# A change to a kernel

A Trainium2 kernel in Tile. Each change is traced through the code before it is run; then its result is given, and at the end why.

## The inputs

From the reference program:

~~~python
D_MODEL = 2048
BATCH = 1
SEQ = 256
DEPTH = 1
POOL_WIDTH = D_MODEL // 2
POOL_WINDOWS = (2, 4, 8, 16)
N_POOL_GROUPS = len(POOL_WINDOWS)
POOL_GROUP = POOL_WIDTH // N_POOL_GROUPS
N_Q_HEADS = 16
N_KV_HEADS = 4
GROUP = N_Q_HEADS // N_KV_HEADS
HEAD_DIM = D_MODEL // N_Q_HEADS
NSA_WIDTH = N_Q_HEADS * HEAD_DIM
KV_WIDTH = N_KV_HEADS * HEAD_DIM
CMP_BLOCK = 32
CMP_STRIDE = 16
CMP_HIDDEN = 2 * HEAD_DIM
SEL_BLOCK = 64
N_SEL = 16
WINDOW = 512
Q_BLOCK = 128
ROPE_THETA = 10000.0
EPS = 1e-6
NEG = -1e30
FORCE = 1e6
N_BRANCHES = 2
IN_SPLITS = (POOL_WIDTH, POOL_WIDTH, NSA_WIDTH, KV_WIDTH, KV_WIDTH, KV_WIDTH, KV_WIDTH,
             KV_WIDTH, KV_WIDTH, NSA_WIDTH, 3 * N_Q_HEADS)
D_IN = sum(IN_SPLITS)
HEAD_DIM_2 = 128
N_HEADS_A = D_MODEL // 256
N_KV_A = max(1, N_HEADS_A // 4)
N_HEADS_B = D_MODEL // 256
GRID_W = 64
NA_ROWS = 8
NA_COLS = 16
ROPE_AXIS_DIM = HEAD_DIM_2 // 2
D_FF = -(-(8 * D_MODEL) // (3 * 256)) * 256
NORM_EPS = 1e-6
def setup_inputs(seed=0):
    out = dict(first_inputs(seed))
    for name, value in second_inputs(seed + 1).items():
        if name != "x":
            out[name + "_2"] = value
    return out
def setup_inputs(seed=0):
    import zlib
    import numpy as np
    out = dict(_drawn_inputs(seed))
    spreads = {}
    factors = {'cmp_pe_k': 8.0,
     'cmp_w1_k': 3.286,
     'cmp_w2_k': 3.148,
     'cmp_pe_v': 7.384,
     'b_merge': 8.0,
     'b_ada_2': 3.214,
     'norm1_w_2': 8.0,
     'q_norm_w_2': 8.0,
     'k_norm_w_2': 8.0,
     'nat_rpb_2': 8.0,
     'norm2_w_2': 3.652}
    for name, (base, spread) in spreads.items():
        noise = np.random.default_rng([zlib.crc32(name.encode()), seed]).standard_normal(out[name].shape)
        drawn = base * np.exp(spread * noise) if base else spread * noise
        out[name] = __import__('jax').numpy.asarray(drawn.astype(out[name].dtype))
    for name, factor in factors.items():
        out[name] = (out[name] * factor).astype(out[name].dtype)
    return out
~~~

## The kernel

This version passes the check below. Parts that the changes do not touch are left out, as marked.

~~~python
from collections import deque
from contextlib import ExitStack
import numpy as np
import concourse.bass as bass
import concourse.tile as tile
from concourse import mybir
from concourse._compat import with_exitstack
F32 = mybir.dt.float32
F32R = mybir.dt.float32r
AF = mybir.ActivationFunctionType
ALU = mybir.AluOpType
AX = mybir.AxisListType
PSUM = bass.MemoryType.PSUM
D = 2048
S = 256
KD = D // 128
D_FF = 5632
FF_PARTS = ((0, 16), (16, 16), (32, 12))
EPS = 1e-6
SCALE = 128.0 ** -0.5
NEG = -1e30
WINDOWS = (2, 4, 8, 16)
COLS = {}
_n = 0
for _name, _w in (("norm_w", 16), ("fin_w", 16), ("pool_scale", 8), ("b_merge", 32), ("c", 16),
                  ("b_ada", 96), ("norm1", 16), ("norm2", 16), ("fin2", 16), ("qn", 1), ("kn", 1),
                  ("rowmask", 8), ("cmadd", 32), ("cm01", 32), ("cosc", 16), ("sinc", 16),
                  ("pe_k", 32), ("pe_v", 32), ("prec", 64)):
    COLS[_name] = (_n, _w)
    _n += _w
NCOLS = _n
TABS = {"ident": (0, 128), "causal": (128, 256), "cos": (384, 256), "sin": (640, 256),
        "cos2": (896, 256), "sin2": (1152, 256)}
NTABS = 1408
HI_BUFS = 4
LO_BUFS = 3
ST_BUFS = 3
class Job:
    def __init__(self, src, units, width=2048, kind="w"):
        self.src = src
        self.units = units
        self.width = width
        self.kind = kind
        self.before = None
        self.after = {}
        self.st = None
@with_exitstack
def two_block_kernel(ctx: ExitStack, tc: tile.TileContext, A, out: bass.AP):
    nc = tc.nc
    const = ctx.enter_context(tc.tile_pool(name="const", bufs=1))
    arena = ctx.enter_context(tc.tile_pool(name="arena", bufs=1))
    wts = ctx.enter_context(tc.tile_pool(name="wts", bufs=1))
    work = ctx.enter_context(tc.tile_pool(name="work", bufs=1))
    psum = ctx.enter_context(tc.tile_pool(name="psum", bufs=1, space=PSUM))
    ctx.enter_context(tc.manual_schedule())
    V, ACT, PE, SP = nc.vector, nc.scalar, nc.tensor, nc.sync
    XW = S + 2
    def big(name, dtype=F32, shape=(128, KD, S)):
        return arena.tile(list(shape), dtype, tag="L16", name=name, bufs=7)
    def quarter(name):
        return arena.tile([128, 4, S], F32, tag="S4", name=name, bufs=4)
    def t1(name="t1"):
        return work.tile([128, S], F32, tag="t1", name=name, bufs=7)
    def sml(w, name="sml"):
        return work.tile([128, w], F32, tag="sml", name=name, bufs=16, padded_shape=[128, 16])
    def p_mm(name="mm"):
        return psum.tile([128, 512], F32, tag="mm", name=name, bufs=3)
    def p_sc(name="sc"):
        return psum.tile([128, 512], F32, tag="sc", name=name, bufs=2)
    def p_tp(name="tp"):
        return psum.tile([128, 512], F32, tag="tp", name=name, bufs=2)
    def p_pv(name="pv"):
        return psum.tile([128, 512], F32, tag="pv", name=name, bufs=1)
    def tt(o, a, b, op):
        V.tensor_tensor(o, a, b, op)
    def mul(o, a, b):
        V.tensor_tensor(o, a, b, ALU.mult)
    def add(o, a, b):
        V.tensor_tensor(o, a, b, ALU.add)
    dq = []
    def flush():
        for fn in dq:
            fn()
        dq.clear()
    def split_to(hi, lo, src, wait=True):
        ACT.activation(hi, src, AF.Copy)
        def f():
            V.tensor_tensor(lo, src, hi.bitcast(F32), ALU.subtract)
        if wait:
            dq.append(f)
        else:
            f()
    cols = const.tile([128, NCOLS], F32, name="cols")
    tabs = const.tile([128, NTABS], F32, name="tabs")
    xt = big("xt")
    ACT.dma_start(cols, A["cols"])
    ACT.dma_start(tabs, A["tabs"])
    def col(name, i=0, n=1):
        o, _ = COLS[name]
        return cols[:, o + i:o + i + n]
    def tab(name):
        o, w = TABS[name]
        return tabs[:, o:o + w]
    ident = tab("ident")
    ones = const.tile([128, 128], F32, name="ones")
    V.memset(ones, 1.0)
    eps = const.tile([128, 1], F32, name="eps")
    V.memset(eps, EPS)
    mod = const.tile([128, 96], F32, name="mod")
    cact = const.tile([128, 16], F32, name="cact")
    a1 = const.tile([128, 16], F32, name="a1")
    af = const.tile([128, 16], F32, name="af")
    def modc(j, k=None):
        return mod[:, j * 16:(j + 1) * 16] if k is None else mod[:, j * 16 + k:j * 16 + k + 1]
# ... lines 115 to 118 left out
    def later(fn, wait=1):
        bg.append((clock[0] + wait, fn))
    def push_item(stages, wait=2):
        items.append((clock[0] + wait, stages))
    def tick():
        clock[0] += 1
        due = [e for e in bg if e[0] <= clock[0]]
        for e in due:
            bg.remove(e)
            e[1]()
        if not items and not any(x is not None for x in pipe):
            return
        new = items.popleft()[1] if items and items[0][0] <= clock[0] else None
        pipe.insert(0, new)
        for age in range(len(pipe) - 1, -1, -1):
            it = pipe[age]
            if it is not None:
                it[age]()
                if age == len(it) - 1:
                    pipe[age] = None
        while pipe and pipe[-1] is None:
            pipe.pop()
    def drain():
        while bg or items or any(x is not None for x in pipe):
            tick()
    def ws(src, K, order, rhs, post):
        tiles = [(n, k) for n in order for k in range(K)]
        st = {}
        def unit(part):
            def f(hi, lo):
                for j, (n, k) in enumerate(part):
                    if k == 0:
                        st[n] = p_sc() if R["wait"] and n >= 3 and K == KD and order[0] == 0 and len(order) == 8 else p_mm()
                    xh, xl = rhs(n, k)
                    ps = st[n][:, :xh.shape[-1]]
                    wh, wl = hi[:, j * 128:(j + 1) * 128], lo[:, j * 128:(j + 1) * 128]
                    PE.matmul(ps, wh, xh, start=(k == 0), stop=False)
                    PE.matmul(ps, wh, xl, start=False, stop=False)
                    PE.matmul(ps, wl, xh, start=False, stop=(k == K - 1))
                    if k == K - 1:
                        st.pop(n)
                        post(n, ps)
            return f
        jobs = []
        assert len(tiles) % 16 == 0
        for i in range(0, len(tiles), 16):
            jobs.append(Job(src[i // 16], [unit(tiles[i:i + 8]), unit(tiles[i + 8:i + 16])]))
        return jobs
    def astat(src, N, lhs, post, K=KD, width=2048):
        kc = width // N
        st = {}
        def unit(ks):
            def f(hi, lo):
                for j, k in enumerate(ks):
                    if k == 0:
                        st[0], st[1] = p_mm(), p_mm()
                    xh, xl = lhs(k)
                    wh, wl = hi[:, j * N:(j + 1) * N], lo[:, j * N:(j + 1) * N]
                    for t in range(2):
                        sl = slice(t * 128, (t + 1) * 128)
                        ps = st[t][:, :N]
                        PE.matmul(ps, xh[:, sl], wh, start=(k == 0), stop=False)
                        PE.matmul(ps, xl[:, sl], wh, start=False, stop=False)
                        PE.matmul(ps, xh[:, sl], wl, start=False, stop=(k == K - 1))
                    if k == K - 1:
                        for t in range(2):
                            post(t, st.pop(t)[:, :N])
            return f
        jobs = []
        for i in range(0, K, kc):
            ks = list(range(i, i + kc))
            jobs.append(Job(src[i // kc], [unit(ks[:kc // 2]), unit(ks[kc // 2:])], width=width))
        return jobs
    ada_jobs = deque()
    ada_acc = {}
    def ada_reduce(p):
# ... lines 195 to 208 left out
    for _p in range(12):
        for _k in range(8):
            src = A["ada"][_k * 256:(_k + 1) * 256, _p * 1024:(_p + 1) * 1024]
            j = Job(src.rearrange("(a p) n -> p a n", p=128), None, kind="ada")
            j.p, j.k = _p, _k
            ada_jobs.append(j)
    def load(j):
        j.st = wts.tile([128, 2048], F32, tag="stage", name="stage", bufs=ST_BUFS)
        dst = j.st[:, :j.width]
        if j.kind == "ada":
            dst = dst.rearrange("p (a n) -> p a n", a=2)
        SP.dma_start(dst, j.src)
    def ada_step(j):
        if j.k == 0:
            ada_reduce(j.p - 1)()
            ada_acc[j.p] = work.tile([128, 1024], F32, tag="ada", name="ada", bufs=1)
# ... lines 225 to 234 left out
    class Stream:
        def __init__(self):
            self.jobs = []
            self.units = []
            self.n_load = 0
            self.n_hi = 0
            self.n_lo = 0
            self.n_mm = 0
            self.hl = {}
        def add(self, jobs):
            for j in jobs:
                i = len(self.jobs)
                self.jobs.append(j)
                if j.kind == "ada":
                    self.units.append((j, 0, True))
                else:
                    self.units += [(j, 0, False), (j, 1, True)]
        def hi_one(self):
            j, half, last = self.units[self.n_hi]
            if j.kind == "w":
                h = j.width // 2
                hi = wts.tile([128, 1024], F32R, tag="hi", name="hi", bufs=HI_BUFS)[:, :h]
                ACT.activation(hi, j.st[:, half * h:(half + 1) * h], AF.Copy)
                self.hl[self.n_hi] = hi
            self.n_hi += 1
        def lo_one(self):
# ... lines 261 to 263 left out
            if j.kind == "w":
                h = j.width // 2
                hi = self.hl[self.n_lo]
                lo = wts.tile([128, 1024], F32R, tag="lo", name="lo", bufs=LO_BUFS)[:, :h]
# ... lines 268 to 271 left out
            self.n_lo += 1
            if last and self.n_load < len(self.jobs):
                load(self.jobs[self.n_load])
                self.n_load += 1
        def ahead(self, a, b):
            return sum(1 for u in range(a, b) if self.units[u][0].kind == "w")
        def step(self):
            u = self.n_mm
            j, half, last = self.units[u]
            loaded = lambda v: self.units[v][0].st is not None
            while self.n_lo < len(self.units) and self.ahead(u, self.n_lo) < LO_BUFS:
                self.lo_one()
            while (self.n_hi < len(self.units) and self.ahead(u, self.n_hi) < HI_BUFS
                   and loaded(self.n_hi)):
                self.hi_one()
            flush()
            hl = self.hl.pop(u, None)
            self.n_mm += 1
            if j.kind == "ada":
                return
            if half == 0 and j.before is not None:
                j.before()
            j.units[half](*hl)
# ... lines 295 to 298 left out
        def run(self):
            while self.n_mm < len(self.units):
                self.step()
            flush()
    stream = Stream()
    def rope(ps, dst, cos, sin):
        a, b = t1("rs"), t1("rc")
        mul(a[0:64], ps[64:128], sin[64:128])
        mul(a[64:128], ps[0:64], sin[0:64])
        mul(b, ps, cos)
        add(dst, a, b)
    def sums(acc, m):
        flush()
        ps = p_pv("sums")
        for j in range(m):
            for t in range(2):
                PE.matmul(ps[:, 2 * j + t:2 * j + t + 1], acc[:, j, t * 128:(t + 1) * 128],
                          ones[:, 0:1], start=True, stop=True)
        return ps
    def rstd_of(src, n):
        r = sml(n, "rstd")
        ACT.activation(r, src, AF.Sqrt, bias=eps, scale=1.0 / D)
        V.reciprocal(r, r)
        return r
    def diag(rcol):
        dg = t1("dg")
        for t in range(2):
            V.tensor_scalar(dg[:, t * 128:(t + 1) * 128], ident, rcol[:, t:t + 1], None, op0=ALU.mult)
        return dg
    def spread(dg, name, keep=True):
        ps = p_pv("spread")
        PE.matmul(ps[:, :S], ones, dg, start=True, stop=True)
        if not keep:
            return ps[:, :S]
        bc = work.tile([128, S], F32, tag=name, name=name, bufs=4 if name == "gm" else 1)
        ACT.activation(bc, ps[:, :S], AF.Copy)
        return bc
    def fresh(ps):
        t = t1("dfr")
        c = sml(1, "dfc")
        V.tensor_copy(c, ps[:, S:S + 1])
        mul(t, ps[:, :S], R["bc"])
        return t, c
    R = {"wait": False}
    held = []
    def hold(post):
        def f(n, ps):
            if R["wait"]:
                held.append((post, n, ps))
            else:
                post(n, ps)
        return f
    def release():
        R["wait"] = False
        for post, n, ps in held:
            post(n, ps)
        held.clear()
    h_hi, h_lo = R["h"] = big("h_hi", F32R), big("h_lo", F32R)
    def rhs_h(n, k):
        return R["h"][0][:, k], R["h"][1][:, k]
    pool_a = big("pool_a", F32, (128, 4096))
    U = pool_a[:, 0:8 * 272].rearrange("p (n t) -> p n t", n=8)
# ... lines 361 to 363 left out
    graw = big("graw", F32, (128, 8, S))
    nc.gpsimd.memset(pool_a, 0.0)
    def post_up(n, ps):
        mul(U[:, n, 16:], ps, R["bc"])
# ... lines 368 to 381 left out
    def post_gp(n, ps):
        mul(graw[:, n], ps, R["bc"])
        if n == 7:
            ACT.activation(graw, graw, AF.Silu)
    def post_mix(n, ps):
        y = t1("y")
        V.scalar_tensor_tensor(y, ps, col("pool_scale", n), graw[:, n], op0=ALU.mult, op1=ALU.mult)
        split_to(R["y"][:, 0, n], R["y"][:, 1, n], y)
    def alloc_y():
        R["y"] = big("ypool", F32R, (128, 2, 8, S))
        R["part"] = big("part")
    gm = {}
    def post_m0(n, ps):
        a, b = t1("gmr"), work.tile([128, S], F32, tag="gm", name="gm", bufs=4)
        mul(a, ps, R["bc"])
        ACT.activation(b, a, AF.Sigmoid, bias=col("b_merge", n))
        gm[n] = b
    def post_po(n, ps):
        mul(R["part"][:, n], ps, gm.pop(n))
    def alloc_kv():
        kv = big("kv", F32, (128, 4, 1024))
        R["ks"] = kv[:, 0].rearrange("p (h t) -> p h t", h=4)
        R["kw"] = kv[:, 1].rearrange("p (h t) -> p h t", h=4)
        R["vs"] = kv[:, 2].rearrange("p (t n) -> p t n", t=2)
        R["vw"] = kv[:, 3].rearrange("p (t n) -> p t n", t=2)
        R["kraw"] = quarter("kraw")
        R["vraw"] = quarter("vraw")
        R["w2c"] = quarter("w2c")[:, 0:2].rearrange("p a (b e) -> p (a b) e", e=128)
        SP.dma_start(R["w2c"], A["w2c"])
    def kb_build(raw, pe):
        kbf = big("kbf", F32, (128, 4096))[:, :1920].rearrange("p (l h n) -> p l h n", l=32, h=4)
        kb = big("kb", F32R, (128, 2, 2048))
        nc.gpsimd.memset(kb[:, :, 1920:].bitcast(F32), 0.0)
        rv = raw.rearrange("p h (n b) -> p h n b", b=16)
        for h in range(4):
# ... lines 417 to 423 left out
    def post_kv(n, ps):
        if n < 4:
            mul(R["kraw"][:, n], ps, R["bc"])
            if n == 3:
                R["kbk"] = kb_build(R["kraw"], col("pe_k", 0, 32))
        elif n < 8:
            mul(R["vraw"][:, n - 4], ps, R["bc"])
        elif n < 12:
            rope(ps, R["ks"][:, n - 8], tab("cos"), tab("sin"))
        else:
            rope(ps, R["kw"][:, n - 12], tab("cos"), tab("sin"))
    def post_v(dst):
        def f(t, ps):
            ACT.activation(R[dst][:, t], ps, AF.Copy, scale=R["rcol"][:, t:t + 1])
        return f
    gates = const.tile([128, 2, 16, 3], F32, name="gates")
    def post_gb(n, ps):
        gt = t1("gt")
        ACT.activation(gt, ps, AF.Copy)
        def f():
            tp = p_tp("gtt").rearrange("p (b k) -> p b k", b=4)
            for t in range(2):
                PE.transpose(tp[:, t], gt[:, t * 128:(t + 1) * 128], ident)
                ACT.activation(gates[:, t], tp[:, t, :48].rearrange("p (h c) -> p h c", c=3),
                               AF.Sigmoid, scale=R["rcol"][:, t:t + 1])
        later(f, 3)
    hdn = const.tile([128, 2, 2, 4, 16], F32, name="hdn")
    nc.gpsimd.memset(hdn, 0.0)
    kcT = const.tile([128, 4, 16], F32, name="kcT")
    vrep = const.tile([128, 4, 128], F32, name="vrep")
# ... lines 454 to 474 left out
    def cmp_t(c, ht):
        tp = p_tp("hdt").rearrange("p (f k) -> p f k", f=4)
        for f2 in range(2):
            PE.transpose(tp[:, f2], ht[:, f2 * 128:(f2 + 1) * 128], ident)
            V.tensor_copy(hdn[:, c, f2, :, 0:15],
                          tp[:, f2, 0:60].rearrange("p (h n) -> p h n", h=4))
        later(cmp_k if c == 0 else cmp_v, 2)
    def cmp_k():
        ps = p_pv("kc")
        for f2 in range(2):
            PE.matmul(ps[:, :64], R["w2c"][:, f2], hdn[:, 0, f2].rearrange("p h n -> p (h n)"),
# ... lines 486 to 495 left out
    def cmp_v():
        hrep = quarter("hrep").rearrange("p (f g) (r c) -> p f (g r) c", f=2, c=128)
        for f2 in range(2):
            for g in range(4):
                V.tensor_copy(hrep[:, f2, g].rearrange("p (r n) -> p r n", n=16),
                              hdn[:, 1, f2, g][:, None, :].to_broadcast([128, 8, 16]))
        ps = p_pv("vc")
        for g in range(4):
            for f2 in range(2):
                PE.matmul(ps[:, g * 128:(g + 1) * 128], hrep[:, f2, g], R["w2c"][:, 2 + f2],
                          start=(f2 == 0), stop=(f2 == 1))
        ACT.activation(vrep, ps.rearrange("p (g e) -> p g e", g=4), AF.Copy)
# ... lines 508 to 521 left out
    def push_group(g):
# ... lines 523 to 539 left out
        def c_n():
            e = pc["e"]
            s = sml(8, "smc")
            V.tensor_reduce(s, e, axis=AX.X, op=ALU.add)
            V.reciprocal(s, s)
            mul(s.rearrange("p (t h) -> p t h", t=2), s.rearrange("p (t h) -> p t h", t=2),
                gates[:, :, g * 4:g * 4 + 4, 0])
            mul(e, e, s[:, :, None].to_broadcast([128, 8, 16]))
            m1 = col("cm01", 0, 32).rearrange("p (t n) -> p t n", t=2)
            for t in range(2):
                mul(e[:, t * 4:t * 4 + 4], e[:, t * 4:t * 4 + 4],
                    m1[:, t][:, None, :].to_broadcast([128, 4, 16]))
        def c_t():
            tp = p_tp("tpc")
            PE.transpose(tp[:, :128], pc["e"].rearrange("p a n -> p (a n)"), ident)
            pc["T"] = work.tile([128, 128], F32, tag="pcT", name="pcT", bufs=2)
            ACT.activation(pc["T"], tp[:, :128], AF.Copy)
# ... lines 557 to 560 left out
    def item1(g, hh, t, pc):
# ... lines 562 to 564 left out
        def s():
# ... lines 566 to 569 left out
            sm = work.tile([128, 2, S], F32, tag="sm", name="sm", bufs=2)
# ... lines 571 to 580 left out
        def nrm():
            sm, ss = st["sm"], st["ss"]
            V.reciprocal(ss, ss)
            mul(ss, ss, gates[:, t, h, 1:3])
            for b in range(2):
                ACT.activation(sm[:, b, :n], sm[:, b, :n], AF.Copy, scale=ss[:, b:b + 1])
        def tr():
            tp = p_tp().rearrange("p (b k) -> p b k", b=4)
            nb = 2 * (t + 1)
            for b in range(2):
                for kt in range(t + 1):
                    PE.transpose(tp[:, b * (t + 1) + kt], st["sm"][:, b, kt * 128:(kt + 1) * 128], ident)
            pT = work.tile([128, 4, 128], F32, tag="pT", name="pT", bufs=1)
            ACT.activation(pT[:, :nb], tp[:, :nb], AF.Copy)
            st["pT"] = pT
            pcm = work.tile([128, 128], F32, tag="pcm", name="pcm", bufs=1)
            V.tensor_scalar(pcm, pc["T"], col("rowmask", t * 4 + hh), None, op0=ALU.mult)
            st["pcm"] = pcm
        def pv():
            o = p_pv()[:, :128]
            PE.matmul(o, vrep[:, g], st["pcm"], start=True, stop=False)
            for b, vv in enumerate(("vs", "vw")):
                for kt in range(t + 1):
                    PE.matmul(o, R[vv][:, kt, g * 128:(g + 1) * 128], st["pT"][:, b * (t + 1) + kt],
                              start=False, stop=(b == 1 and kt == t))
            of = t1("of")[:, :128]
            sl = slice(t * 128, (t + 1) * 128)
# ... lines 608 to 612 left out
    def post_m1(n, ps):
        if n == 0:
            R["gm1"] = big("gm1")
        mul(R["gm1"][:, n], ps, R["bc"])
    def gate1(n):
        gm[n] = work.tile([128, S], F32, tag="gm", name="gm", bufs=4)
        ACT.activation(gm[n], R["gm1"][:, n], AF.Sigmoid, bias=col("b_merge", 16 + n))
    def post_no(n, ps):
        if n == 0:
            R["m_hi"], R["m_lo"] = big("m_hi", F32R), big("m_lo", F32R)
            gate1(0)
        if n < KD - 1:
            gate1(n + 1)
        b = gm.pop(n)
        mul(b, ps, b)
        add(b, b, R["part"][:, n])
        split_to(R["m_hi"][:, n], R["m_lo"][:, n], b)
    def load_xres():
        drain()
        R["xres"] = big("xres")
    def xres_part(i):
        def f():
            SP.dma_start(R["xres"][:, 4 * i:4 * i + 4], A["xT"][:, 4 * i:4 * i + 4])
        return f
    def prep_x1():
        R["x"] = big("x1")
        R["acc"] = work.tile([128, 2, S], F32, tag="pT", name="acc", bufs=1)
        V.scalar_tensor_tensor(a1, modc(1), 1.0, col("norm1", 0, 16), op0=ALU.add, op1=ALU.mult)
        mul(af, a1, col("fin_w", 0, 16))
        prep_xa(modc(0))
    def prep_xa(sh):
        R["xa"] = big("xa_hi", F32R, (128, KD, XW)), big("xa_lo", F32R, (128, KD, XW))
        sh3 = sh[:, :, None]
        split_to(R["xa"][0][:, :, S:S + 1], R["xa"][1][:, :, S:S + 1], sh3, False)
        for t in R["xa"]:
            ACT.activation(t[:, :, S + 1:S + 2], sh3, AF.Copy, scale=0.0)
    def xa_split(n, x, acol):
        hi, lo = R["xa"]
        ACT.activation(hi[:, n, :S], x, AF.Copy, scale=acol)
        dq.append(lambda: V.scalar_tensor_tensor(lo[:, n, :S], x, acol, hi[:, n, :S].bitcast(F32),
                                                 op0=ALU.mult, op1=ALU.subtract))
    def rhs_xa(k):
        return R["xa"][0][:, k], R["xa"][1][:, k]
    def sq_acc(n, x, scaled):
        acc = R["acc"]
        dst = acc if n == 0 else work.tile([128, 2, S], F32, tag="sm", name="sq", bufs=2)
        m = 2 if scaled else 1
        ACT.activation(dst[:, 0], x, AF.Square)
        if scaled:
            ACT.activation(dst[:, 1], x, AF.Square, scale=col("fin_w", n))
        if n:
            dq.append(lambda: add(acc[:, :m], acc[:, :m], dst[:, :m]))
    def post_wo(n, ps):
        add(R["x"][:, n], ps, R["xres"][:, n])
        xa_split(n, R["x"][:, n], af[:, n:n + 1])
        sq_acc(n, R["x"][:, n], True)
    up_gp = ws(A["wp"], KD, range(8), rhs_h, hold(post_up)) + ws(A["wp"][8:], KD, range(8), rhs_h, post_gp)
    def rhs_mix(n, k):
        g = n // 2
        return pooled[:, 0, 2 * g + k], pooled[:, 1, 2 * g + k]
    mix = ws(A["wmix"], 2, range(8), rhs_mix, post_mix)
    mix[0].before = alloc_y
    def rhs_y(n, k):
        return R["y"][:, 0, k], R["y"][:, 1, k]
    m0 = ws(A["wm0"], KD, range(16), rhs_h, post_m0)
    po = ws(A["wpo"], 8, range(16), rhs_y, post_po)
    mpo = []
    for i in range(8):
        mpo += [m0[2 * i], m0[2 * i + 1], po[i]]
    kvj = ws(A["wkv"], KD, range(16), rhs_h, post_kv)
    kvj[0].before = alloc_kv
    def lhs_h(k):
        return rhs_h(0, k)
    vj = astat(A["wv"], 512, lhs_h, post_v("vs")) + astat(A["wv"][4:], 512, lhs_h, post_v("vw"))
    gbj = ws(A["wgb"], KD, range(1), rhs_h, post_gb)
    ckj = cmp_jobs(A["wc"], 0, "kbk")
    cvj = cmp_jobs(A["wc"][4:], 1, "kbv")
    def build_kbv():
        R["kbv"] = kb_build(R["vraw"], col("pe_v", 0, 32))
    gbj[0].before = build_kbv
    qg = ws(A["wqg"], KD, range(32), rhs_h, post_qg)
    m1 = ws(A["wm1"], KD, range(16), rhs_h, post_m1)
    qgm = qg[:8]
    for g in range(1, 4):
        qgm += qg[8 * g:8 * g + 8] + m1[2 * g - 2:2 * g]
    qgm += m1[6:]
    def rhs_o(n, k):
        return R["o_hi"][:, k], R["o_lo"][:, k]
    def rhs_m(n, k):
        return R["m_hi"][:, k], R["m_lo"][:, k]
    no = ws(A["wno"], KD, range(16), rhs_o, post_no)
    no[0].before = load_xres
    for i in range(4):
        no[2 + 3 * i].before = xres_part(i)
    wo = ws(A["wo"], KD, range(16), rhs_m, post_wo)
    wo[0].before = prep_x1
    def mixed(jobs, every, n_max):
        res, n = [], 0
        for i, j in enumerate(jobs):
            res.append(j)
            if (i + 1) % every == 0 and n < n_max and ada_jobs:
                res.append(ada_jobs.popleft())
                n += 1
        return res
    stream.add(up_gp[:4])
    kc = kvj[:8]
    for i in range(4):
        kc += [kvj[8 + i], ckj[i]]
    kc += vj[:4] + gbj
    for i in range(4):
        kc += [kvj[12 + i], cvj[i]]
    kc += vj[4:]
    stream.add(up_gp[4:6])
    stream.add(mixed(up_gp[6:] + mix + mpo, 2, 96))
    stream.add(mixed(kc, 7, 96))
    stream.add(mixed(qgm, 4, 96))
    stream.add(mixed(no + wo, 5, 96))
    ms = const.tile([128, 8, 2], F32, name="ms")
    scq = const.tile([128, 8, 2], F32, name="scq")
    nscq = const.tile([128, 8, 2], F32, name="nscq")
    B = {}
    def stats_block2():
        ps = sums(R["acc"], 2)
        r1 = rstd_of(ps[:, 0:2], 2)
        rr = sml(2, "rr")
        mul(rr, r1, r1)
        mul(rr, rr, ps[:, 2:4])
        r2 = rstd_of(rr, 2)
        mul(rr, r1, r2)
        B["dg"] = diag(rr), diag(r1)
    def new_h(acols, sh, jobs):
        t = {}
        def piece(ks):
            def f():
                if ks[0] == 0:
                    R["h"] = big("h_hi", F32R), big("h_lo", F32R)
                hh, hl = R["h"]
                for k in ks:
                    if k < KD:
                        t[k] = t1("hx")
                        V.scalar_tensor_tensor(t[k], R["x"][:, k], acols[:, k:k + 1], R["bc"],
                                               op0=ALU.mult, op1=ALU.mult)
                        ACT.activation(hh[:, k], t[k], AF.Identity, bias=modc(sh, k))
                    if k >= 2:
                        V.scalar_tensor_tensor(hl[:, k - 2], t[k - 2], modc(sh, k - 2),
                                               hh[:, k - 2].bitcast(F32), op0=ALU.add, op1=ALU.subtract)
            return f
        cuts = [0, 3, 5, 7, 9, 11, 13, 15, 18]
        for i in range(8):
            jobs[i // 2].after[i % 2] = piece(range(cuts[i], cuts[i + 1]))
    def start_block2():
        drain()
        R["wait"] = True
        for nm, w in (("k", "kn"), ("q", "qn")):
            for c in ("cos2", "sin2"):
                R[c + nm] = tab(c if nm == "q" else c[:3])
                ACT.activation(R[c + nm], tab(c), AF.Copy, scale=col(w))
        kvb = big("kvb", F32, (128, 4096))
        B["kb"] = kvb[:, 0:2048].rearrange("p (h t) -> p h t", h=8)
        B["vb"] = kvb[:, 2048:4096].rearrange("p (t n) -> p t n", t=2)
    def start_a():
        a_t = big("a_t", F32, (128, 4096))
        B["qa"] = a_t[:, 0:2048].rearrange("p (h t) -> p h t", h=8)
        B["ka"] = a_t[:, 2048:2560].rearrange("p (h t) -> p h t", h=2)
        B["va"] = a_t[:, 2560:3072].rearrange("p (t n) -> p t n", t=2)
        R["oa"] = big("oa", F32R, (128, 2, 8, S))
    def spread_block2():
        dg, dg1 = B["dg"]
        R["bc"] = spread(dg, "bc")
        r1b = spread(dg1, "gm")
        release()
        def xb_step(k):
            def f():
                V.scalar_tensor_tensor(R["x"][:, k], R["x"][:, k], col("fin_w", k), r1b,
                                       op0=ALU.mult, op1=ALU.mult)
            return f
        for k in range(KD):
            later(xb_step(k), 20 + k)
    def post_ka(n, ps):
        sqk = t1("sqk")
        ACT.activation(sqk, ps, AF.Square)
        kr = work.tile([128, S], F32, tag="gm", name="kr", bufs=4)
        rope(ps, kr, R["cos2k"], R["sin2k"])
        def f():
            p = p_pv("kms")
            PE.matmul(p[:, :S], ones, sqk, start=True, stop=True)
            r = t1("rk")
            ACT.activation(r, p[:, :S], AF.Sqrt, bias=eps, scale=1.0 / 128)
            V.reciprocal(r, r)
            mul(B["ka"][:, n], kr, r)
        later(f, 2)
    def post_va(t, ps):
        ACT.activation(B["va"][:, t], ps, AF.Copy)
    def post_qa(n, ps):
        sqq = t1("sqq")
        ACT.activation(sqq, ps, AF.Square)
        rope(ps, B["qa"][:, n], R["cos2q"], R["sin2q"])
        def f():
            p = p_tp("qms").rearrange("p (b k) -> p b k", b=4)
            for t in range(2):
                PE.transpose(p[:, t], sqq[:, t * 128:(t + 1) * 128], ident)
            V.tensor_reduce(ms[:, n], p[:, 0:2], axis=AX.X, op=ALU.add)
            if n == 7:
                ACT.activation(ms, ms, AF.Sqrt, bias=eps, scale=1.0 / 128)
                V.reciprocal(ms, ms)
                V.tensor_scalar(scq, ms, SCALE, None, op0=ALU.mult)
                V.tensor_scalar(nscq, ms, -SCALE, None, op0=ALU.mult)
                for h in range(8):
                    push_item(item2(h, "a"))
        later(f, 2)
    early = []
    def post_vb(j):
        def f(t, ps):
            ACT.activation(B["vb"][:, t, j * 512:(j + 1) * 512], ps, AF.Copy)
            if j == 1 and t == 1:
                B["vb_done"] = True
                for h in early:
                    push_item(item2(h, "b"))
        return f
    qb = {}
    def post_kqb(n, ps):
        h, r = divmod(n, 2)
        if r == 0:
            dst = B["kb"][:, h]
        else:
            if h % 4 == 0:
                qb[h // 4] = quarter("qb")
            dst = qb[h // 4][:, h % 4]
        if n < 6:
            ps, c = fresh(ps)
            ACT.activation(dst, ps, AF.Identity, bias=c)
        else:
            ACT.activation(dst, ps, AF.Copy)
        if r == 1:
            if "vb_done" in B:
                push_item(item2(h, "b"))
            else:
                early.append(h)
    def item2(h, which):
        st = {}
        def ld():
            bt = work.tile([128, 2, S], F32, tag="bias", name="bias", bufs=1)
            SP.dma_start(bt, A["bias"][h])
            B["bias", h] = bt
        def s():
            sc = p_sc().rearrange("p (t k) -> p t k", t=2)
            q = B["qa"][:, h] if which == "a" else qb[h // 4][:, h % 4]
            k = B["ka"][:, h // 4] if which == "a" else B["kb"][:, h]
            for t in range(2):
                PE.matmul(sc[:, t], q[:, t * 128:(t + 1) * 128], k, start=True, stop=True)
            sm = work.tile([128, 2, S], F32, tag="sm", name="sm", bufs=2)
            mx, ss = sml(2, "mx"), sml(2, "ss")
            if which == "a":
                V.tensor_reduce(mx, sc, axis=AX.X, op=ALU.max)
                mul(mx, mx, nscq[:, h])
                src = sc
            else:
                V.scalar_tensor_tensor(sm.rearrange("p t k -> p (t k)"), sc.rearrange("p t k -> p (t k)"),
                                       SCALE, B["bias", h].rearrange("p t k -> p (t k)"),
                                       op0=ALU.mult, op1=ALU.add)
                V.tensor_reduce(mx, sm, axis=AX.X, op=ALU.max)
                V.tensor_scalar(mx, mx, -1.0, None, op0=ALU.mult)
                src = sm
            for t in range(2):
                ACT.activation(sm[:, t], src[:, t], AF.Exp, bias=mx[:, t:t + 1],
                               scale=scq[:, h, t:t + 1] if which == "a" else 1.0,
                               accum_out=ss[:, t:t + 1])
            st["sm"], st["ss"] = sm, ss
        def nrm():
            V.reciprocal(st["ss"], st["ss"])
            for t in range(2):
                ACT.activation(st["sm"][:, t], st["sm"][:, t], AF.Copy, scale=st["ss"][:, t:t + 1])
        def tr():
            tp = p_tp().rearrange("p (k q) -> p k q", k=2)
            for kt in range(2):
                for t in range(2):
                    PE.transpose(tp[:, kt, t * 128:(t + 1) * 128],
                                 st["sm"][:, t, kt * 128:(kt + 1) * 128], ident)
            pT = work.tile([128, 2, S], F32, tag="pT", name="pT", bufs=1)
            ACT.activation(pT, tp, AF.Copy)
            st["pT"] = pT
        def pv():
            o = p_pv()[:, :S]
            for kt in range(2):
                v = B["va"][:, kt, (h // 4) * 128:(h // 4) * 128 + 128] if which == "a" else \
                    B["vb"][:, kt, h * 128:(h + 1) * 128]
                PE.matmul(o, v, st["pT"][:, kt], start=(kt == 0), stop=(kt == 1))
            if which == "b" and "ob" not in R:
                R["ob"] = big("ob", F32R, (128, 2, 8, S))
            dst = R["oa"] if which == "a" else R["ob"]
            split_to(dst[:, 0, h], dst[:, 1, h], o)
        return [s, nrm, tr, pv] if which == "a" else [ld, s, nrm, tr, pv]
    def post_gate(n, ps):
        b = work.tile([128, S], F32, tag="gm", name="gm", bufs=4)
        ACT.activation(b, ps, AF.Sigmoid)
        gm[n] = b
    def post_oa(n, ps):
        if n == 0:
            R["part"] = big("part2")
        mul(R["part"][:, n], ps, gm.pop(n))
    def post_ob(n, ps):
        if n == 0:
            R["m_hi"], R["m_lo"] = big("m_hi2", F32R), big("m_lo2", F32R)
        b = gm.pop(n)
        mul(b, ps, b)
        add(b, b, R["part"][:, n])
        split_to(R["m_hi"][:, n], R["m_lo"][:, n], b)
    def post_wo2(n, ps):
        if n == 0:
            R["acc"] = work.tile([128, 2, S], F32, tag="pT", name="acc", bufs=1)
            V.scalar_tensor_tensor(a1, modc(4), 1.0, col("norm2", 0, 16), op0=ALU.add, op1=ALU.mult)
            prep_xa(modc(3))
        V.scalar_tensor_tensor(R["x"][:, n], ps, modc(2, n), R["x"][:, n], op0=ALU.mult, op1=ALU.add)
        xa_split(n, R["x"][:, n], a1[:, n:n + 1])
        sq_acc(n, R["x"][:, n], False)
    def rhs_of(key):
        def f(n, k):
            return R[key][:, 0, k], R[key][:, 1, k]
        return f
    def rhs_kq(n, k):
        return rhs_xa(k) if n < 6 else rhs_h(n, k)
    kaj = ws(A["wka"], KD, range(2), rhs_h, post_ka)
    vaj = astat(A["wva"], 256, lhs_h, post_va)
    qaj = ws(A["wqa"], KD, range(8), rhs_h, post_qa)
    vbj = astat(A["wvb"], 512, lhs_h, post_vb(0)) + astat(A["wvb"][4:], 512, lhs_h, post_vb(1))
    kqj = ws(A["wkqb"], KD, range(16), rhs_kq, hold(post_kqb))
    kqj[0].after[1] = stats_block2
    kqj[1].after[0] = spread_block2
    new_h(af, 0, kqj[2:6])
    kaj[0].before = start_a
    gaj = ws(A["wga"], KD, range(16), rhs_h, post_gate)
    oaj = ws(A["woa"], 8, range(16), rhs_of("oa"), post_oa)
    gbj2 = ws(A["wgb2"], KD, range(16), rhs_h, post_gate)
    obj = ws(A["wob"], 8, range(16), rhs_of("ob"), post_ob)
    wo2 = ws(A["wo2"], KD, range(16), rhs_m, post_wo2)
    jl = kqj[:6] + kaj + qaj + vaj + vbj + kqj[6:]
    for i in range(8):
        jl += [gaj[2 * i], gaj[2 * i + 1], oaj[i]]
    obj[0].before = drain
    for i in range(8):
        jl += [gbj2[2 * i], gbj2[2 * i + 1], obj[i]]
    jl += wo2
    jl[0].before = start_block2
    stream.add(mixed(jl[:-16], 2, 80 - (96 - len(ada_jobs))) + jl[-16:])
    assert len(ada_jobs) <= 16
    def start_ffn():
        drain()
        R["wait"] = True
    def stats_ffn():
        B["dg"] = diag(rstd_of(sums(R["acc"], 1)[:, 0:2], 2))
    def spread_ffn():
        R["bc"] = spread(B["dg"], "bc")
        release()
    hid = {}
    sgt = {}
    def make_ff(p, n0, cnt):
        def post_gu(n, ps):
            f, r = divmod(n, 2)
            i = f - n0
            if r == 0:
                if i == 0:
                    hid[p] = (big("f_hi", F32R), big("f_lo", F32R))
                sgt[f] = work.tile([128, S], F32, tag="gm", name="sgt", bufs=4)
                if n < 6:
                    ps, c = fresh(ps)
                    ACT.activation(sgt[f], ps, AF.Silu, bias=c)
                else:
                    ACT.activation(sgt[f], ps, AF.Silu)
            else:
                b = sgt.pop(f)
                if n < 6:
                    ps, c = fresh(ps)
                    V.scalar_tensor_tensor(b, ps, c, b, op0=ALU.add, op1=ALU.mult)
                else:
                    mul(b, ps, b)
                split_to(hid[p][0][:, i], hid[p][1][:, i], b)
        def post_dn(n, ps):
            V.scalar_tensor_tensor(R["x"][:, n], ps, modc(5, n), R["x"][:, n], op0=ALU.mult, op1=ALU.add)
            if p == 2:
                if n == 0:
                    R["acc"] = work.tile([128, 2, S], F32, tag="pT", name="acc", bufs=1)
                    R["fin"] = big("fin")
                sq_acc(n, R["x"][:, n], False)
                ACT.activation(R["fin"][:, n], R["x"][:, n], AF.Copy, scale=col("fin2", n))
        def rhs_f(n, k):
            return hid[p][0][:, k], hid[p][1][:, k]
        def rhs_gu(n, k):
            return rhs_xa(k) if n < 6 else rhs_h(n, k)
        return (ws(A["wgu"][2 * n0:], KD, range(2 * n0, 2 * (n0 + cnt)), rhs_gu, hold(post_gu)),
                ws(A["wd"][n0:], cnt, range(16), rhs_f, post_dn))
    fj = []
    for p, (n0, cnt) in enumerate(FF_PARTS):
        gu, dn = make_ff(p, n0, cnt)
        fj += gu + dn
    fj[0].before = start_ffn
    fj[0].after[1] = stats_ffn
    fj[1].after[0] = spread_ffn
    new_h(a1, 3, fj[2:6])
    stream.add(fj[:8] + mixed(fj[8:32], 1, 16) + fj[32:])
    assert not ada_jobs
    def xload(qd):
        SP.dma_start(xt[:, 4 * qd:4 * qd + 4], A["xT"][:, 4 * qd:4 * qd + 4])
    def xsplit(k):
        ACT.activation(h_hi[:, k], xt[:, k], AF.Copy, scale=col("norm_w", k))
        V.scalar_tensor_tensor(h_lo[:, k], xt[:, k], col("norm_w", k), h_hi[:, k].bitcast(F32),
                               op0=ALU.mult, op1=ALU.subtract)
    j0 = stream.jobs[0]
    j0.st = wts.tile([128, 2048], F32, tag="stage", name="stage", bufs=ST_BUFS)
    SP.dma_start(j0.st[:, :1024], j0.src[:, :1024])
    xload(0)
    xload(1)
    SP.dma_start(j0.st[:, 1024:], j0.src[:, 1024:])
    xload(2)
    xload(3)
    stream.n_load = 1
    load(stream.jobs[1])
    load(stream.jobs[2])
    xn = big("xn", F32, (128, 2, D))
    for t in range(2):
        SP.dma_start(xn[:, t], A["x"][t * 128:(t + 1) * 128, :])
    stream.n_load = 3
    stream.hi_one()
    for k in range(2):
        xsplit(k)
    stream.lo_one()
    for k in range(2, 8):
        xsplit(k)
    stream.lo_one()
    for k in range(8, 16):
        xsplit(k)
    R["wait"] = True
    ss = sml(2, "xss")
    for _ in range(5):
        stream.step()
    ACT.activation(xn[:, 0], xn[:, 0], AF.Square, accum_out=ss[:, 0:1])
    V.scalar_tensor_tensor(xn[:, 1], xn[:, 1], 1.0, xn[:, 1], op0=ALU.mult, op1=ALU.mult,
                           accum_out=ss[:, 1:2])
    stream.step()
    sd = sml(2, "xsd")
    ACT.activation(sd, ss, AF.Sqrt, bias=eps, scale=1.0 / D)
    stream.step()
    R["rcol"] = const.tile([128, 2], F32, name="rcol1")
    V.reciprocal(R["rcol"], sd)
    dg = diag(R["rcol"])
    stream.step()
    R["bc"] = spread(dg, "bc")
    release()
    for nm in ("cos", "sin"):
        mul(tab(nm), tab(nm), R["bc"])
    ACT.activation(cact, col("c", 0, 16), AF.Silu)
    stream.run()
    drain()
    dg = diag(rstd_of(sums(R["acc"], 1)[:, 0:2], 2))
    rb = spread(dg, "bc")
    fin = R["fin"]
    for i in range(8):
        f2 = fin[:, 2 * i:2 * i + 2]
        e = nc.gpsimd if i in (1, 4) else V
        e.tensor_tensor(f2, f2, rb[:, None, :].to_broadcast([128, 2, S]), ALU.mult)
    for i in (0, 2, 1, 3, 5, 6, 4, 7):
        (SP if i % 2 else ACT).dma_start(out[:, 2 * i:2 * i + 2], fin[:, 2 * i:2 * i + 2])
def _tiles(w, order=None):
    k, n = w.shape[0] // 128, w.shape[1] // 128
    t = w.reshape(k, 128, n, 128).transpose(2, 0, 1, 3)
    if order is not None:
        t = t[order]
    t = t.reshape(n * k // 16, 16, 128, 128).transpose(0, 2, 1, 3)
    return np.ascontiguousarray(t).reshape(n * k // 16, 128, 2048)
def _rows(w, n):
    k = w.shape[0] // 128
    kc = 2048 // n
    t = w.reshape(k // kc, kc, 128, n).transpose(0, 2, 1, 3)
    return np.ascontiguousarray(t).reshape(k // kc, 128, 2048)
def _rope_tab(ang):
    c, s = np.cos(ang).T, np.sin(ang).T
    return np.concatenate([c, c], 0), np.concatenate([s, -s], 0)
def _arrays(I):
    f = np.float32
    a = {k: np.asarray(v) for k, v in I.items()}
    r = {}
    r["x"] = a["x"][0]
    r["xT"] = np.ascontiguousarray(a["x"][0].T.reshape(KD, 128, S).transpose(1, 0, 2))
    cv = np.zeros((128, NCOLS), f)
    def put(name, v):
        o, w = COLS[name]
        cv[:, o:o + w] = v
    def pcol(v):
        return v.reshape(-1, 128).T
    perm = np.concatenate([np.arange(0, 128, 2), np.arange(1, 128, 2)])
    put("norm_w", pcol(a["norm_w"][0]))
    put("fin_w", pcol(a["final_norm_w"]))
    put("pool_scale", pcol(a["pool_scale"][0]))
    put("b_merge", pcol(a["b_merge"][0]))
    put("c", pcol(a["c_2"][0]))
    put("b_ada", pcol(a["b_ada_2"][0]))
    put("norm1", pcol(a["norm1_w_2"][0]))
    put("norm2", pcol(a["norm2_w_2"][0]))
    put("fin2", pcol(a["final_w_2"]))
    put("qn", a["q_norm_w_2"][0][perm][:, None])
    put("kn", a["k_norm_w_2"][0][perm][:, None])
    put("rowmask", (np.arange(128)[:, None] // 16 == np.arange(8)[None]).astype(f))
    t = np.arange(S)
    nn = np.arange(16)
    valid = (nn[None] * 16 + 31 <= t[:, None]) & (nn[None] < 15)
    vv = valid.reshape(2, 128, 16).transpose(1, 0, 2).reshape(128, 32)
    put("cmadd", np.where(vv, f(0), f(NEG)))
    put("cm01", vv.astype(f))
    inv = (10000.0 ** (-np.arange(64, dtype=f) / 64)).astype(f)
    ang = t.astype(f)[:, None] * inv[None]
    angc = (nn * 16 + 31).astype(f)[:, None] * inv[None]
    cc, sc = _rope_tab(angc)
    put("cosc", cc)
    put("sinc", sc)
    put("pe_k", a["cmp_pe_k"][0].T)
    put("pe_v", a["cmp_pe_v"][0].T)
    t16 = np.arange(16)
    put("prec", np.concatenate([1.0 / np.minimum(t16 + 1, w) for w in WINDOWS])[None].astype(f))
    r["cols"] = cv
    tb = np.zeros((128, NTABS), f)
    tb[:, 0:128] = np.eye(128)
    tb[:, 256:384] = np.where(np.arange(128)[:, None] >= np.arange(128)[None], f(0), f(NEG))
    tb[:, 384:640], tb[:, 640:896] = _rope_tab(ang)
    row, cl = (t // 64).astype(f), (t % 64).astype(f)
    inv2 = (10000.0 ** (-np.arange(0, 64, 2, dtype=f) / 64)).astype(f)
    ang2 = np.concatenate([row[:, None] * inv2[None], cl[:, None] * inv2[None]], 1)
    tb[:, 896:1152], tb[:, 1152:1408] = _rope_tab(ang2)
    r["tabs"] = tb
# ... lines 1140 to 1149 left out
    o = np.cumsum([0, 1024, 1024, 2048, 512, 512, 512, 512, 512, 512, 2048, 48])
    u_p, g_p, q, kc, vc, ks, vs, kw, vw, gn, gb = [w[:, o[i]:o[i + 1]] for i in range(11)]
    r["wp"] = _tiles(np.concatenate([u_p, g_p], 1))
    mx = a["pool_mix"][0].reshape(4, 2, 128, 2, 128).transpose(2, 0, 3, 1, 4)
# ... lines 1154 to 1156 left out
    r["wpo"] = _tiles(a["w_pool_out"][0])
    r["wkv"] = _tiles(np.concatenate([kc, vc, ks, kw], 1))
    r["wv"] = np.concatenate([_rows(vs, 512), _rows(vw, 512)])
    r["wgb"] = _tiles(np.concatenate([gb, np.zeros((D, 80), f)], 1))
    def cmpw(v):
        return v.reshape(4, 8, 128, 256).transpose(0, 2, 1, 3).reshape(4, 128, 2048)
# ... lines 1163 to 1165 left out
    r["wno"] = _tiles(a["w_nsa_out"][0])
    r["wo"] = _tiles(a["w_out"][0])
    r["ada"] = a["w_ada_2"][0]
    w = a["w_in_2"][0]
    o = np.cumsum([0, 1024, 256, 256, 1024, 1024, 1024, 2048, 2048])
    qa, ka, va, qb, kb, vb, ga, gb = [w[:, o[i]:o[i + 1]] for i in range(8)]
    def halves(m):
        return m.reshape(D, -1, 128)[:, :, perm].reshape(D, -1)
# ... lines 1174 to 1188 left out
def kernel(**inputs):
# ... lines 1190 to 1193 left out
    A = {k: nc.dram_tensor(f"in_{k}", v.shape, mybir.dt.from_np(v.dtype), kind="ExternalInput").ap()
         for k, v in arrays.items()}
    out = nc.dram_tensor("out", (128, KD, S), F32, kind="ExternalOutput").ap()
# ... lines 1197 to 1202 left out
~~~

## The check

Each version is built for the chip and then run in the instruction-level simulator with its race detector on. The run must end, and the outputs must be finite and agree with the reference within bounds. A version can fail by a data race, a semaphore race, a deadlock, NaN or inf, wrong values, a read of memory that it has not written, or a refusal by the build. The simulator fills memory that was never written with NaN and refuses most reads of bytes that still belong to an earlier tile. Tile gives a tile its slot at its first write; tiles of one tag take their slots in the order in which the code first writes them, while other ready work may be reordered; a deadlock over slots is found when the kernel is built. The race detector takes semaphore waits and drains, with what follows from them, as order. Queue order serves between TensorE's matmuls and transposes, except in the row-tile case below; on another engine it does not order a compute instruction's write after an earlier compute instruction's read, whatever the distance. It also counts as data races, when nothing orders them, two engines on one PSUM bank and 32-partition quadrant, reads included; two matmuls from different row tiles of one tiling mode into one bank and quadrant; and two Pool instructions in which different Q7 cores both read or both write the same 16 partitions, the cores being counted from each operand's start partition. A wait on an engine's compute instruction covers its earlier compute instructions. Most reads of SBUF or PSUM bytes last written under another tensor's name are refused, padding included.

## Change 1, to the kernel above

~~~diff
--- before.py
+++ after.py
@@ -35,6 +35,7 @@
 HI_BUFS = 4
 LO_BUFS = 3
 ST_BUFS = 3
+NDEF = 8
 class Job:
     def __init__(self, src, units, width=2048, kind="w"):
         self.src = src
@@ -706,13 +707,13 @@
         no[2 + 3 * i].before = xres_part(i)
     wo = ws(A["wo"], KD, range(16), rhs_m, post_wo)
     wo[0].before = prep_x1
-    def mixed(jobs, every, n_max):
-        res, n = [], 0
+    def mixed(jobs, count):
+        res, done = [], 0
         for i, j in enumerate(jobs):
             res.append(j)
-            if (i + 1) % every == 0 and n < n_max and ada_jobs:
+            while done < count * (i + 1) // len(jobs):
                 res.append(ada_jobs.popleft())
-                n += 1
+                done += 1
         return res
     stream.add(up_gp[:4])
     kc = kvj[:8]
@@ -722,11 +723,11 @@
     for i in range(4):
         kc += [kvj[12 + i], cvj[i]]
     kc += vj[4:]
-    stream.add(up_gp[4:6])
-    stream.add(mixed(up_gp[6:] + mix + mpo, 2, 96))
-    stream.add(mixed(kc, 7, 96))
-    stream.add(mixed(qgm, 4, 96))
-    stream.add(mixed(no + wo, 5, 96))
+    stream.add(up_gp[4:8])
+    stream.add(mixed(up_gp[8:] + mix + mpo, 16))
+    stream.add(mixed(kc, 6))
+    stream.add(mixed(qgm, 12))
+    stream.add(mixed(no + wo, 6))
     ms = const.tile([128, 8, 2], F32, name="ms")
     scq = const.tile([128, 8, 2], F32, name="scq")
     nscq = const.tile([128, 8, 2], F32, name="nscq")
@@ -757,8 +758,8 @@
                         V.scalar_tensor_tensor(hl[:, k - 2], t[k - 2], modc(sh, k - 2),
                                                hh[:, k - 2].bitcast(F32), op0=ALU.add, op1=ALU.subtract)
             return f
-        cuts = [0, 3, 5, 7, 9, 11, 13, 15, 18]
-        for i in range(8):
+        cuts = [0, 2, 4, 5, 7, 8, 10, 11, 13, 14, 16, 18]
+        for i in range(11):
             jobs[i // 2].after[i % 2] = piece(range(cuts[i], cuts[i + 1]))
     def start_block2():
         drain()
@@ -838,7 +839,7 @@
             if h % 4 == 0:
                 qb[h // 4] = quarter("qb")
             dst = qb[h // 4][:, h % 4]
-        if n < 6:
+        if n < NDEF:
             ps, c = fresh(ps)
             ACT.activation(dst, ps, AF.Identity, bias=c)
         else:
@@ -930,7 +931,7 @@
             return R[key][:, 0, k], R[key][:, 1, k]
         return f
     def rhs_kq(n, k):
-        return rhs_xa(k) if n < 6 else rhs_h(n, k)
+        return rhs_xa(k) if n < NDEF else rhs_h(n, k)
     kaj = ws(A["wka"], KD, range(2), rhs_h, post_ka)
     vaj = astat(A["wva"], 256, lhs_h, post_va)
     qaj = ws(A["wqa"], KD, range(8), rhs_h, post_qa)
@@ -938,14 +939,14 @@
     kqj = ws(A["wkqb"], KD, range(16), rhs_kq, hold(post_kqb))
     kqj[0].after[1] = stats_block2
     kqj[1].after[0] = spread_block2
-    new_h(af, 0, kqj[2:6])
+    new_h(af, 0, kqj[2:8])
     kaj[0].before = start_a
     gaj = ws(A["wga"], KD, range(16), rhs_h, post_gate)
     oaj = ws(A["woa"], 8, range(16), rhs_of("oa"), post_oa)
     gbj2 = ws(A["wgb2"], KD, range(16), rhs_h, post_gate)
     obj = ws(A["wob"], 8, range(16), rhs_of("ob"), post_ob)
     wo2 = ws(A["wo2"], KD, range(16), rhs_m, post_wo2)
-    jl = kqj[:6] + kaj + qaj + vaj + vbj + kqj[6:]
+    jl = kqj[:NDEF] + kaj + qaj + vaj + vbj + kqj[NDEF:]
     for i in range(8):
         jl += [gaj[2 * i], gaj[2 * i + 1], oaj[i]]
     obj[0].before = drain
@@ -953,8 +954,7 @@
         jl += [gbj2[2 * i], gbj2[2 * i + 1], obj[i]]
     jl += wo2
     jl[0].before = start_block2
-    stream.add(mixed(jl[:-16], 2, 80 - (96 - len(ada_jobs))) + jl[-16:])
-    assert len(ada_jobs) <= 16
+    stream.add(jl[:18] + mixed(jl[18:-20], 40) + jl[-20:])
     def start_ffn():
         drain()
         R["wait"] = True
@@ -973,14 +973,14 @@
                 if i == 0:
                     hid[p] = (big("f_hi", F32R), big("f_lo", F32R))
                 sgt[f] = work.tile([128, S], F32, tag="gm", name="sgt", bufs=4)
-                if n < 6:
+                if n < NDEF:
                     ps, c = fresh(ps)
                     ACT.activation(sgt[f], ps, AF.Silu, bias=c)
                 else:
                     ACT.activation(sgt[f], ps, AF.Silu)
             else:
                 b = sgt.pop(f)
-                if n < 6:
+                if n < NDEF:
                     ps, c = fresh(ps)
                     V.scalar_tensor_tensor(b, ps, c, b, op0=ALU.add, op1=ALU.mult)
                 else:
@@ -997,7 +997,7 @@
         def rhs_f(n, k):
             return hid[p][0][:, k], hid[p][1][:, k]
         def rhs_gu(n, k):
-            return rhs_xa(k) if n < 6 else rhs_h(n, k)
+            return rhs_xa(k) if n < NDEF else rhs_h(n, k)
         return (ws(A["wgu"][2 * n0:], KD, range(2 * n0, 2 * (n0 + cnt)), rhs_gu, hold(post_gu)),
                 ws(A["wd"][n0:], cnt, range(16), rhs_f, post_dn))
     fj = []
@@ -1007,8 +1007,8 @@
     fj[0].before = start_ffn
     fj[0].after[1] = stats_ffn
     fj[1].after[0] = spread_ffn
-    new_h(a1, 3, fj[2:6])
-    stream.add(fj[:8] + mixed(fj[8:32], 1, 16) + fj[32:])
+    new_h(a1, 3, fj[2:8])
+    stream.add(fj[:8] + mixed(fj[8:28], 16) + fj[28:])
     assert not ada_jobs
     def xload(qd):
         SP.dma_start(xt[:, 4 * qd:4 * qd + 4], A["xT"][:, 4 * qd:4 * qd + 4])
@@ -1067,10 +1067,10 @@
     fin = R["fin"]
     for i in range(8):
         f2 = fin[:, 2 * i:2 * i + 2]
-        e = nc.gpsimd if i in (1, 4) else V
+        e = nc.gpsimd if i in (1, 3, 5) else V
         e.tensor_tensor(f2, f2, rb[:, None, :].to_broadcast([128, 2, S]), ALU.mult)
-    for i in (0, 2, 1, 3, 5, 6, 4, 7):
-        (SP if i % 2 else ACT).dma_start(out[:, 2 * i:2 * i + 2], fin[:, 2 * i:2 * i + 2])
+    for i in (0, 2, 1, 4, 3, 6, 7, 5):
+        (SP if i in (0, 1, 3, 7) else ACT).dma_start(out[:, 2 * i:2 * i + 2], fin[:, 2 * i:2 * i + 2])
 def _tiles(w, order=None):
     k, n = w.shape[0] // 128, w.shape[1] // 128
     t = w.reshape(k, 128, n, 128).transpose(2, 0, 1, 3)
~~~

### Trace

1. Hunks in diff order.
 - Constant `NDEF = 8`.
 - `mixed(jobs, count)`: spreads exactly `count` ada jobs, popping `ada_jobs` without an emptiness guard.
 - Block 1 stream: `up_gp[4:8]` plain, then counts 16, 6, 12, 6.
 - `new_h`: 11 pieces with 12 cuts. Touches tag "t1" (7 slots), `h_hi`/`h_lo` (tag "L16", 7 slots) and `after` hooks.
 - `post_kqb`, `rhs_kq`, `new_h(af, 0, kqj[2:8])`, `jl`: the deferred path covers n=6,7 too. Touches "mm" banks (258 columns), `early`, tags "t1" and "sml".
 - Block 2 stream: `jl[:18]` plain, 40 ada jobs over `jl[18:-20]`, the last 20 plain; one assert removed.
 - `post_gu`, `rhs_gu`, `new_h(a1, 3, fj[2:8])`, `mixed(fj[8:28], 16)`.
 - Tail: Pool multiplies i=1,3,5; new DMA order and queues.

2. Ada count. There are 12 × 8 = 96 jobs. 16+6+12+6 = 40, +40 = 80, +16 = 96. In `while done < count * (i + 1) // len(jobs)` the last trip gives `count` exactly, so no `popleft` meets an empty deque and `assert not ada_jobs` holds. Lengths: `up_gp[8:]`+mix+mpo = 8+1+24 = 33; kc = 8+8+4+1+8+4 = 33; qgm = 8+30+10 = 48; no+wo = 32; `jl[18:-20]` = 62; fj slice 20. Every ratio is below 1, so two ada jobs never stand side by side.

3. First ada job: could it read `cact` before it is written? 16*(i+1)//33 reaches 1 at i=2, so it follows 8+3 = 11 jobs, as unit 22. The opening runs 8 steps (units 0..7) and `lo_one` looks ahead by 3 weight units, so it reaches about unit 10 before `ACT.activation(cact, ...)` is emitted. Closed.

4. Is `mod` ready at each reader? `modc(0)` and `modc(1)` are p=0..3, 32 jobs, read in `prep_x1` at `wo[0].before`. Jobs before no+wo: 34 (old 17+4+12 = 33). Job 33 has p=4, k=0 and runs `ada_reduce(j.p - 1)()` for p=3; it is the 11th in qgm, after job 44 of 48. The old one followed job 48. Earlier than before, so closed.

5. `modc(2..4)` are p=4..9, 80 jobs, read at `post_wo2` n=0. The old stream also had 80 before wo2, the last after jl index 81, leaving 2 jobs. jl has 36+24+24+16 = 100 jobs. The new last ada follows jl index 79, leaving 4. The trigger that reduces p=9 is not at the printed `j.k == 0` line, since job 81 comes after wo2 in both versions. It lies in left-out lines of `ada_step`, so its exact delay cannot be read, but the slack has grown.

6. `modc(5)` is p=10,11, first read by `post_dn` at `fj[32]`, half 1. The last ada now follows fj[27] (old fj[23]): 4 whole jobs remain before fj[32], against 8. Does this shrink too far? The same kind of last reduce (p=9, k=7) had 2 jobs plus one job of matmuls in the passing kernel before n=0 read it. Four plus one is more than that, so the unseen delay fits. The 40th job (p=4, k=7) now ends block 1; `start_block2` calls `drain()`, which runs whatever is queued in `bg`, and its columns (`modc(2)`) are not needed until wo2.

7. `new_h` pieces: [0,1],[2,3],[4],[5,6],[7],[8,9],[10],[11,12],[13],[14,15],[16,17]. The k<16 parts cover 0..15, and `hl[:, k-2]` for k=2..17 covers 0..15. Piece i sits at `jobs[i // 2].after[i % 2]`; i=10 is `jobs[5].after[0]`, that is kqj[7] half 0. First reader of the new h: `kaj` through `rhs_h`, after kqj[7] half 1. In the FFN it is fj[8]. Both follow the last piece, and `kqj[0].after[1]` and `kqj[1].after[0]` are not overwritten.

8. Does `xb_step(k)` rescale x before a piece reads it? Call kqj[1] half 0 tick T. Piece i is at T+1+i//2, so k=0 at T+1, k=7 at T+3 and k=15 (piece 9) at T+5. `later(xb_step(k), 20 + k)` gives T+20 for k=0 and T+35 for k=15. The exact place of the tick inside `step` is left out, but a shift of one cannot close a gap of 18 or more. With no ada in `jl[:18]` two units make one tick.

9. `r1b` holds a "gm" slot (4) until T+35. kaj ends at T+9, qaj at T+17, vaj at T+19. Other "gm" users by then: two `kr`. That is three of four; `post_gate` first comes with `gaj[0]`, the weight job right after T+35. No cycle.

10. "t1" slots: `t[k]` lives until the k+2 trip. Between lie two more hx tiles and at most two or three `dfr`, below 7. Middle trip: t[7] (piece 4) is last read at k=9 in piece 5, past hx 8, 9 and one or two `dfr`. `dfc` has 16 slots and is read by the ACT instruction emitted right after it.

11. Deferred n=6,7: `rhs_kq` gives 258 columns, inside a 512-column bank; `fresh(ps)` copies column S and scales `ps[:, :S]` by `R["bc"]`, then Identity adds c. Column S of xa holds `sh`, written in `prep_xa`, so the result equals W·h. Writer and reader both test `n < NDEF`, in `post_gu` too. For p=1, n starts at 32, so only p=0 takes this path.

12. "L16" space. Block 2 at kqj[2..7]: x1, xa_hi, xa_lo, kvb, h_hi, h_lo = 6. `start_a` now follows kqj[7], the last xa read: a_t takes slot 7, oa and later ob take the xa slots. FFN at fj[2..7]: x1, xa×2, f×2, h×2 = 7, with f first written at fj[1] and h at fj[2]. That is exactly full, and the m, part2, oa and ob tiles have had their last read by then. The next claims (f for p=1) come long after fj[7] frees xa.

13. Items. `early` now holds h=0..3; kb[:,3] and qb[0][:,3] are written at n=6,7, before vbj pushes. The a items are queued two ticks after qaj n=7, and about 20 jobs (20 ticks) follow before oaj[0], against roughly 13 ticks needed. For b, `obj[0].before = drain` empties the pipe. The one-slot "bias" tile is safe because `tick` runs the oldest stage first: s of h precedes ld of h+1.

14. Tail. Pool reads `fin` and `rb`, both SBUF, all operands from partition 0 over 128 partitions, so each Q7 core keeps its own 16; the Trainium skill bars Pool only from PSUM. The order (0,2,1,4,3,6,7,5) names each slice once, and each DMA reads a slice written under `fin`, a dependency that Tile tracks. Closed.

15. Weighing. No fault was found. The riskiest access is `modc(5)` in `post_dn` with its shortened lead, closed by the tighter p=9 case in step 5; next is the full "L16" tag in the FFN, closed by first-write order. The forecast is that the version passes.

Verdict before the run: it passes the check (chance of passing: 89 in 100).

### Result

The version passed the check.

## Why change 1 passed

A near version read memory that it had not written, or went out of bounds:

~~~text
RuntimeError: Attempt to read data for sbuf tensor mod_81 (id: 11) accessed memory that's partially uninitialized
~~~

From that version to this one:

~~~diff
--- before.py
+++ after.py
@@ -955,5 +955,5 @@
     jl += wo2
     jl[0].before = start_block2
-    stream.add(jl[:18] + mixed(jl[18:-16], 40) + jl[-16:])
+    stream.add(jl[:18] + mixed(jl[18:-20], 40) + jl[-20:])
     def start_ffn():
         drain()
@@ -1009,5 +1009,5 @@
     fj[1].after[0] = spread_ffn
     new_h(a1, 3, fj[2:8])
-    stream.add(fj[:8] + mixed(fj[8:32], 16) + fj[32:])
+    stream.add(fj[:8] + mixed(fj[8:28], 16) + fj[28:])
     assert not ada_jobs
     def xload(qd):
~~~

The change could most easily have broken where `mod` is read after its last ada job. `ada_jobs` fills `mod` eight columns per p, so `modc(2)` to `modc(4)` need p=4 to 9 (80 jobs, counted from p=0) before `post_wo2` n=0, and `modc(5, n)` needs p=10 before `post_dn` n=0 and p=11 before n=8.

The printed `mixed` places the last of its `count` ada jobs right after the last job of its slice. `jl[18:-20]` ends at jl[79], so four jobs (80 to 83) stand before `wo2`. `fj[8:28]` ends at fj[27], so four stand before fj[32]. The old kernel left two and eight.

The near version used `jl[18:-16]` and `fj[8:32]`, with no job between the last ada job and `wo2`, or fj[32]. Its message names `mod_81` as partly uninitialized: some columns had no write yet when they were read.

The code decides this: a reader emitted before its writer has no earlier write to depend on. The message names no reading instruction. `post_wo2` n=0 is the one reader with a zero gap, since it reads all of `modc(4)`, p=9 included. `post_dn` n=0 reads the single column `modc(5, 0)`, of p=10, which the ada job p=11, k=0 reduces at the latest, and p=11 is first read at n=8, eight jobs after fj[32]. The reduce delay sits in left-out lines of `ada_step`, and neither cut was run alone.

On a chip. No chip run of this version is shown, and a pass in the simulator leaves that open.

The trace in hindsight. The forecast was right. Step 5 decided it: it counted four jobs between the last ada job and `wo2`, against two in the passing kernel. Step 6 is wrong to hold p=11 to fj[32], and step 15 to call `modc(5)` the riskiest access: `post_dn` reads one column per n, so p=11 is first read at n=8, and the tight place is `modc(4)` in `post_wo2`. Step 10 is wrong on a small point: for odd n in `post_gu` a Vector instruction, not ACT, reads `c`. Steps 5 and 6 both rest on left-out lines of `ada_step` for the reduce delay; the trace said so and used the old two-job gap as its bound. The result settles that four is enough in the simulator before `wo2`, and that the "t1", "gm" and "L16" slots of steps 9, 10 and 12 bring no deadlock when the kernel is built.

To carry over. When background jobs that fill a table are respaced in a stream, count the jobs left between the last one and the first reader of its columns, and compare that gap with the smallest one already passing, because a delayed write may be emitted after the read.
